# A change to a kernel

A Trainium2 kernel in Tile for eight cores. Each change is traced through the code before it is run; then its result is given, and at the end why.

## The inputs

From the reference program:

~~~python
D_MODEL = 1024
BATCH = 1
SEQ = 256
DEPTH = 1
N_HEADS_ATTN = 8
HEAD_DIM = 64
ROPE_DIM = HEAD_DIM // 4
ROPE_THETA = 500000.0
N_HEADS_IDX = 8
IDX_DIM = 64
TOPK_MAX = 256
Q_BLOCK = 128
N_POOL_GROUPS = 4
POOL_GROUP_DIM = 64
POOL_WINDOWS = (2, 4, 8, 16)
N_MEM = 256
N_HEADS_MEM = 4
N_BRANCHES = 3
N_EXPERTS = 32
TOP_K = 4
D_EXPERT = D_MODEL
SWIGLU_ALPHA = 1.702
SWIGLU_LIMIT = 7.0
MOE_BLOCK = 128
EPS = 1e-6
ATTN_W = N_HEADS_ATTN * HEAD_DIM
POOL_W = N_POOL_GROUPS * POOL_GROUP_DIM
MEM_W = N_HEADS_MEM * HEAD_DIM
IDXQ_W = N_HEADS_IDX * IDX_DIM
IN_SPLITS = (ATTN_W, ATTN_W, ATTN_W, IDXQ_W, IDX_DIM, N_HEADS_IDX, POOL_W, MEM_W)
IN_W = sum(IN_SPLITS)
kernel_name = "hybrid_dsa_pool_memory_moe_block"
_drawn_inputs = setup_float32
def setup_float32(seed: int = 0) -> dict:
    key = jax.random.key(0)
    ks = jax.random.split(key, 24)
    f32 = jnp.float32
    L = DEPTH
    def nrm(k, shape, fan_in):
        return jax.random.normal(k, shape, f32) * (fan_in ** -0.5)
    def gain(k, shape):
        return 1.0 + 0.05 * jax.random.normal(k, shape, f32)
    def bias(k, shape, s=0.02):
        return s * jax.random.normal(k, shape, f32)
    return {
        "x": jax.random.normal(ks[0], (BATCH, SEQ, D_MODEL), f32),
        "mem": jax.random.normal(ks[1], (BATCH, N_MEM, D_MODEL), f32),
        "norm_mix_g": gain(ks[2], (L, D_MODEL)),
        "w_in": nrm(ks[3], (L, D_MODEL, IN_W), D_MODEL),
        "w_gate": nrm(ks[4], (L, D_MODEL, N_BRANCHES * D_MODEL), D_MODEL),
        "b_gate": bias(ks[5], (L, N_BRANCHES * D_MODEL)),
        "w_proj_attn": nrm(ks[6], (L, ATTN_W, D_MODEL), ATTN_W),
        "w_proj_pool": nrm(ks[7], (L, POOL_W, D_MODEL), POOL_W),
        "w_proj_mem": nrm(ks[8], (L, MEM_W, D_MODEL), MEM_W),
        "pool_w_group": nrm(ks[9], (L, N_POOL_GROUPS, POOL_GROUP_DIM, POOL_GROUP_DIM), POOL_GROUP_DIM),
        "pool_scale": gain(ks[10], (L, POOL_W)),
        "mem_norm_g": gain(ks[11], (L, D_MODEL)),
        "w_mem_kv": nrm(ks[12], (L, D_MODEL, 2 * MEM_W), D_MODEL),
        "w_out": nrm(ks[13], (L, D_MODEL, D_MODEL), D_MODEL),
        "norm_ffn_g": gain(ks[14], (L, D_MODEL)),
        "w_router": nrm(ks[15], (L, D_MODEL, N_EXPERTS), D_MODEL),
        "b_router": bias(ks[16], (L, N_EXPERTS), 0.01),
        "w_up": nrm(ks[17], (L, N_EXPERTS, D_MODEL, 2 * D_EXPERT), D_MODEL),
        "b_up": bias(ks[18], (L, N_EXPERTS, 2 * D_EXPERT)),
        "w_down": nrm(ks[19], (L, N_EXPERTS, D_EXPERT, D_MODEL), D_EXPERT),
        "b_down": bias(ks[20], (L, N_EXPERTS, D_MODEL)),
        "norm_final_g": gain(ks[21], (D_MODEL,)),
    }
def setup_float32(seed=0):
    import zlib
    import numpy as np
    out = dict(_drawn_inputs(seed))
    spreads = {}
    factors = {'b_gate': 3.714, 'mem_norm_g': 3.436, 'b_up': 5.587, 'b_down': 6.378}
    for name, (base, spread) in spreads.items():
        noise = np.random.default_rng([zlib.crc32(name.encode()), seed]).standard_normal(out[name].shape)
        drawn = base * np.exp(spread * noise) if base else spread * noise
        out[name] = __import__('jax').numpy.asarray(drawn.astype(out[name].dtype))
    for name, factor in factors.items():
        out[name] = (out[name] * factor).astype(out[name].dtype)
    return out
def setup_inputs():
    return {k: jnp.asarray(v).astype(jnp.bfloat16) for k, v in setup_float32(0).items()}
~~~

## The kernel

This version passes the check below. Lines that stand in the diff are not repeated here, as marked.

~~~python
import numpy as np
import concourse.bass as bass
import concourse.tile as tile
from concourse import mybir
BF = mybir.dt.bfloat16
HF = mybir.dt.float16
F32 = mybir.dt.float32
ACT = mybir.ActivationFunctionType
OP = mybir.AluOpType
AX = mybir.AxisListType
C8 = ("core_a", "core_b", "hbm")
# ... lines 12 to 17 stand in the diff
        "w_proj_pool": (None, None, C8),
        "w_proj_mem": (None, None, C8),
        "w_out": (None, C8, None),
        "w_up": (None, C8, None, None),
        "b_up": (None, C8, None),
# ... lines 23 to 172 stand in the diff
    mm = nc.tensor.matmul
    ps1 = tc.alloc_tile_pool(name="ps1", bufs=1, space=bass.MemoryType.PSUM)
    def PM(shape, name, dt=F32):
        return ps1.tile(shape, dt, name=name, tag="m", bufs=6)
    def PT(shape, name, dt=HF):
        return ps1.tile(shape, dt, name=name, tag="t", bufs=2)
    def norm_T(src, g, name):
        ss = T([128, 2], F32, name + "ss")
        ms = T([128, 2], F32, name + "ms")
        rs = T([128, 2], F32, name + "rs")
        xn = T([128, 2, 1024], HF, name + "xn")
        xT = T([128, 8, 256], HF, name + "xT")
        for b in range(2):
            nc.scalar.activation(junk[:], src[:, b, :], ACT.Square, accum_out=ss[:, b : b + 1])
        nc.vector.tensor_scalar(ms[:], ss[:], 1.0 / 1024, EPS, op0=OP.mult, op1=OP.add)
        nc.gpsimd.tensor_tensor(rs[:], ms[:], mhalf[:], op=OP.pow)
        for b in range(2):
            nc.vector.tensor_scalar_mul(xn[:, b, :], src[:, b, :], rs[:, b : b + 1])
            pt = PT([128, 8, 128], "pt")
            xv = xn[:, b, :].rearrange("p (a c) -> p c a", c=8)
            for c in range(8):
                nc.tensor.transpose(pt[:, c, :], xv[:, c, :], ident)
            nc.vector.tensor_tensor(xT[:, :, b * 128 : b * 128 + 128], pt[:], g[:].unsqueeze(2).to_broadcast([128, 8, 128]), op=OP.mult)
        return xT
    xT = norm_T(xsb, gmix, "x")
    psA = PM([128, 2, 256], "psA")
    for g, w in enumerate((wA, wB)):
        for c in range(8):
            mm(psA[:, g, :], lhsT=w[:, c, :], rhs=xT[:, c, :], start=c == 0, stop=c == 7)
    raw = T([128, 2, 256], HF, "raw")
    nc.scalar.copy(raw[:], psA[:])
    psR = PM([128, 2, 256], "psR")
# ... lines 205 to 212 stand in the diff
    nc.vector.tensor_tensor(kik[:], t1[:, 1, :], t2[:, 1, :], op=OP.add)
    psV = PM([128, 2, 129], "psV")
    for b in range(2):
        for c in range(8):
            mm(psV[:, b, :], lhsT=xT[:, c, b * 128 : b * 128 + 128], rhs=wV[:, c, :], start=c == 0, stop=c == 7)
    iwf = T([128, 2], F32, "iwf")
    nc.vector.tensor_copy(iwf[:], psV[:, :, 128])
    vu = T([128, 2, 128], HF, "vu")
    nc.scalar.copy(vu[:], psV[:, :, 0:128])
    psS = PM([128, 2, 256], "psS")
    for b in range(2):
        mm(psS[:, b, :], lhsT=qiq[64:128, b * 128 : b * 128 + 128], rhs=kik[64:128, :].rearrange("p (b S i) -> p S b i", b=2, S=8), start=True, stop=True)
    scp = T([128, 2, 256], HF, "scp")
    for b in range(2):
        nc.vector.tensor_scalar(scp[:, b, :], psS[:, b, :], 0.0, iwf[:, b : b + 1], op0=OP.max, op1=OP.mult)
    scr = T([128, 2, 256], HF, "scr")
    send(scr[:], scp[:], rearrange="R (S i) b s -> S (R i) b s", sizes={"i": 16})
# ... lines 230 to 238 stand in the diff
    for _ in range(8):
# ... lines 240 to 246 stand in the diff
    send(mba[:], mkb[:], repeat="R (b i) s -> S (R i) b s", sizes={"i": 16})
    psQ = PM([64, 256], "psQ")
    for c in range(8):
# ... lines 250 to 266 stand in the diff
        mm(psK[:], lhsT=wmk[:, c, :], rhs=mT[:, c, :], start=c == 0, stop=c == 7)
    km = T([64, 256], HF, "km")
    nc.scalar.copy(km[:], psK[:])
    psVm = PM([128, 2, 32], "psVm")
    for b in range(2):
        for c in range(8):
            mm(psVm[:, b, :], lhsT=mT[:, c, b * 128 : b * 128 + 128], rhs=wmv[:, c, :], start=c == 0, stop=c == 7)
    vm = T([128, 2, 32], HF, "vm")
    nc.scalar.copy(vm[:], psVm[:])
    def softmax_T(psL, name):
        mx = T([128, 2], F32, name + "mx")
        nc.vector.reduce_max(mx[:], psL[:], axis=AX.X)
        nm = T([128, 2], F32, name + "nm")
        nc.vector.tensor_scalar(nm[:], mx[:], -0.125, None, op0=OP.mult)
        p = T([128, 2, 256], HF, name + "p")
        sm = T([128, 2], F32, name + "sm")
        for b in range(2):
            nc.scalar.activation(p[:, b, :], psL[:, b, :], ACT.Exp, bias=nm[:, b : b + 1], scale=0.125, accum_out=sm[:, b : b + 1])
        ri = T([128, 2], F32, name + "ri")
        nc.vector.reciprocal(ri[:], sm[:])
        for b in range(2):
            nc.vector.tensor_scalar_mul(p[:, b, :], p[:, b, :], ri[:, b : b + 1])
        pt = PT([128, 2, 256], "ptp")
        for s in range(2):
            for b in range(2):
                nc.tensor.transpose(pt[:, s, b * 128 : b * 128 + 128], p[:, b, s * 128 : s * 128 + 128], ident)
        pT = T([128, 2, 256], HF, name + "pT")
        nc.vector.tensor_copy(pT[:], pt[:])
        return pT
    psLm = PM([128, 2, 256], "psLm")
# ... lines 297 to 312 stand in the diff
    psL = PM([128, 2, 256], "psL")
    for b in range(2):
        mm(psL[:, b, :], lhsT=qiq[0:64, b * 128 : b * 128 + 128], rhs=kik[0:64, :], start=True, stop=False)
        mm(psL[:, b, :], lhsT=ident, rhs=mba[:, b, :], start=False, stop=True)
    pTa = softmax_T(psL, "sa")
    psY = PM([64, 256], "psY")
    for s in range(2):
# ... lines 320 to 331 stand in the diff
    nc.vector.scalar_tensor_tensor(m1[:], gt[:, 1, :], 1.0, psPP[0][:], op0=OP.add, op1=OP.mult)
# ... lines 333 to 340 stand in the diff
    hp = T([128, 2, 1024], HF, "hp", "A")
    for b in range(2):
        for f in range(2):
            psH = PM([128, 512], "psH")
            mm(psH[:], lhsT=mg[:, b * 128 : b * 128 + 128], rhs=wo[:, f * 512 : f * 512 + 512], start=True, stop=True)
            if f == 0:
                nc.scalar.mul(hp[:, b, 0:512], psH[:], 0.5)
            else:
                nc.vector.tensor_scalar_mul(hp[:, b, 512:1024], psH[:], 0.5)
    hr = T([128, 2, 1024], HF, "hr", "xxn")
    send(hr[:], hp[:], rearrange="R (S i) b f -> S (R i) b f", sizes={"i": 16})
    mfq = T([128, 128], F32, "mfq")
    nc.vector.tensor_copy(mfq[:], kk[:, KM : KM + 128])
    def fold(ps, r):
        for q in range(4):
            for b in range(2):
                mm(ps[32 * q : 32 * q + 32, :], lhsT=kk[:, KSEL + 32 * b : KSEL + 32 * b + 32], rhs=r[:, b, 256 * q : 256 * q + 256], start=b == 0, stop=b == 1)
    def row_rstd(h, PSP, name):
        ss = T([128, 1], F32, name + "ss")
        nc.scalar.activation(junk[:, 0:256], h[:], ACT.Square, accum_out=ss[:])
        psN = PSP([128, 1], name + "psN")
        mm(psN[:], lhsT=mfq[:], rhs=ss[:], start=True, stop=True)
        ms = T([128, 1], F32, name + "ms")
        nc.vector.tensor_scalar(ms[:], psN[:], 1.0 / 1024, EPS, op0=OP.mult, op1=OP.add)
        rs = T([128, 1], F32, name + "rs")
        nc.gpsimd.tensor_tensor(rs[:], ms[:], mhalf[:, 0:1], op=OP.pow)
        return rs
    psHs = PM([128, 256], "psHs")
    fold(psHs, hr)
    h = T([128, 256], F32, "h")
    nc.vector.tensor_tensor(h[:], psHs[:], xo[:], op=OP.add)
    rs2 = row_rstd(h, PM, "n2")
    xn2 = T([128, 256], HF, "xn2")
    nc.vector.scalar_tensor_tensor(xn2[:], h[:], rs2[:], g2[:], op0=OP.mult, op1=OP.mult)
    xall = T([128, 8, 256], HF, "xall", "C")
    send(xall[:], xn2[:], repeat="R (q i) f -> S (R i) q f", sizes={"i": 16})
    ptx = PT([128, 2, 128], "ptx")
    for k in range(2):
        nc.tensor.transpose(ptx[:, k, :], xn2[:, k * 128 : k * 128 + 128], ident)
# ... lines 380 to 386 stand in the diff
    lg = T([32, 32], F32, "lg")
    nc.vector.tensor_copy(lg[:], psLg[:])
    t8 = T([32, 8], F32, "t8")
    nc.vector.max(t8[:], lg[:])
    nv = T([32, 1], F32, "nv")
    nc.vector.tensor_scalar(nv[:], t8[:, 0:1], -1.0, None, op0=OP.mult)
    ex = T([32, 32], F32, "ex")
    nc.scalar.activation(ex[:], lg[:], ACT.Exp, bias=nv[:])
    gm = T([32, 32], F32, "gm")
    gs = T([32, 1], F32, "gs")
    nc.vector.scalar_tensor_tensor(gm[:], lg[:], t8[:, 3:4], ex[:], op0=OP.is_ge, op1=OP.mult, accum_out=gs[:])
    gi = T([32, 1], F32, "gi")
    nc.vector.reciprocal(gi[:], gs[:])
    gts = T([32, 32], F32, "gts")
    nc.vector.tensor_scalar_mul(gts[:], gm[:], gi[:])
    gl = T([128, 2, 4], F32, "gl")
    send(gl[:], gts[:], rearrange="R (b i) (S e) -> S (R i) b e", sizes={"i": 16})
    glb = T([128, 2, 4], HF, "glb")
    nc.vector.tensor_copy(glb[:], gl[:])
# ... lines 406 to 415 stand in the diff
    P = T([128, 8, CAP], HF, "P")
# ... lines 417 to 423 stand in the diff
        psX = PM([128, 2, 4 * CAP], "psX")
        for k in range(2):
            dc = dp * 2 + k
            for b in range(2):
                mm(psX[:, k, :], lhsT=xall[:, dp * 2 + b, k * 128 : k * 128 + 128], rhs=P[:, 4 * b : 4 * b + 4, :], start=b == 0, stop=b == 1)
        if dp % 2 == 0:
# ... lines 430 to 440 stand in the diff
        nc.tensor.transpose(pt4[:, b, :], glb[:, b, :], ident)
    gT4 = T([4, 2, 128], HF, "gT4")
    nc.vector.tensor_copy(gT4[:], pt4[:])
    ps1.release()
    ps2 = tc.alloc_tile_pool(name="ps2", bufs=1, space=bass.MemoryType.PSUM)
    accs = [[ps2.tile([128, 512], F32, name="acc%d%d" % (b, f)) for f in range(2)] for b in range(2)]
# ... lines 447 to 458 stand in the diff
        nc.vector.tensor_scalar(gS[:], pu[0][:], 7.0, None, op0=OP.min)
        th = T([128, 8, CAP], F32, "th%d" % e, ("wB", "wg1")[e % 2])
        nc.scalar.activation(th[:], gS[:], ACT.Tanh, scale=0.851)
        lt = T([128, 8, CAP], F32, "lt%d" % e, ("t1", "wg2")[e % 2])
        nc.vector.tensor_scalar(lt[:], pu[1][:], -7.0, 7.0, op0=OP.max, op1=OP.min)
# ... lines 464 to 482 stand in the diff
        nc.scalar.copy(mp[:, b, 512:1024], accs[b][1][:])
    ps2.release()
    ps3 = tc.alloc_tile_pool(name="ps3", bufs=1, space=bass.MemoryType.PSUM)
    mr = T([128, 2, 1024], HF, "mr", "xxn")
    send(mr[:], mp[:], rearrange="R (S i) b f -> S (R i) b f", sizes={"i": 16})
    psF = ps3.tile([128, 256], F32, name="psF")
    fold(psF, mr)
    hf = T([128, 256], F32, "hf")
    nc.vector.tensor_tensor(hf[:], psF[:], h[:], op=OP.add)
    rsf = row_rstd(hf, lambda s, n: ps3.tile(s, F32, name=n), "nf")
    of = T([128, 256], BF, "of")
    nc.vector.scalar_tensor_tensor(of[:], hf[:], rsf[:], gf[:], op0=OP.mult, op1=OP.mult)
    oall = T([128, 4, 2, 256], BF, "oall", "mxn")
    send(oall[:].rearrange("p q b f -> p (q b) f"), of[:], repeat="R (q i) f -> S (R i) q f", sizes={"i": 16})
    ov = outs[0][0].rearrange("(R b i) (q f) -> b q R i f", R=8, b=2, q=4)
    for b in range(2):
        for q in range(4):
            (nc.sync if b else nc.scalar).dma_start(out=ov[b, q], in_=oall[:, q, b, :])
    ps3.release()
    wp.release()
    sb.release()
~~~

## The check

Each version is built for the chip and then run in the instruction-level simulator with its race detector on. The run must end, and the outputs must be finite and agree with the reference within bounds. A version can fail by a data race, a semaphore race, a deadlock, NaN or inf, wrong values, a read of memory that it has not written, or a refusal by the build. The simulator fills memory that was never written with NaN and refuses most reads of bytes that still belong to an earlier tile. Tile gives a tile its slot at its first write; tiles of one tag take their slots in the order in which the code first writes them, while other ready work may be reordered; a deadlock over slots is found when the kernel is built.

## Change 1, to the kernel above

~~~diff
--- before.py
+++ after.py
@@ -12,6 +12,7 @@
 RG = [list(range(8))]
 EPS = 1e-6
 CAP = 64
+DEPTH = 4
 def input_shard_spec():
     return {
         "w_proj_attn": (None, None, C8),
@@ -23,150 +24,160 @@
         "w_down": (None, C8, None, None),
         "b_down": (None, C8, None),
     }
-def _core_consts():
-    t = np.arange(256)
-    inv = 500000.0 ** (-np.arange(8) / 8.0)
-    ang = t[None, :] * inv[:, None]
-    cos = np.ones((64, 256))
-    sin = np.zeros((64, 256))
-    cos[0:8], cos[8:16] = np.cos(ang), np.cos(ang)
-    sin[0:8], sin[8:16] = np.sin(ang), np.sin(ang)
-    tau = np.array([32 * S + 16 * b + i for b in range(2) for S in range(8) for i in range(16)])
-    cos = np.concatenate([cos, cos], 0)[:, tau]
-    sin = np.concatenate([sin, sin], 0)[:, tau]
-    out = np.zeros((8, 128, 1280))
-    for c in range(8):
-        w = (2, 4, 8, 16)[c // 2]
-        s = tau[:, None]
-        tt = tau[None, :]
-        lo = np.maximum(tt + 1 - w, 0)
-        B = ((s >= lo) & (s <= tt)) / (tt + 1 - lo) - (s == tt)
-        own = np.array([32 * c + 16 * b + i for b in range(2) for i in range(16)])
-        out[c, :, 0:256] = cos
-        out[c, :, 256:512] = sin
-        out[c, :, 512:768] = B[0:128]
-        out[c, :, 768:1024] = B[128:256]
-        out[c, 0:32, 1024:1280] = np.arange(256)[None, :] <= own[:, None]
+TAU = np.array([32 * S + 16 * b + i for b in range(2) for S in range(8) for i in range(16)])
+def _rope_consts():
+    ang = TAU[None, :] * (500000.0 ** (-np.arange(8) / 8.0))[:, None]
+    out = np.zeros((16, 2, 256))
+    out[0:8, 0], out[8:16, 0] = np.cos(ang), np.cos(ang)
+    out[0:8, 1], out[8:16, 1] = np.sin(ang), np.sin(ang)
     return out.astype(np.float16)
-KI, KR, KSEL, KM, KU, K1, KIO, KOH, KW = 0, 128, 256, 320, 448, 576, 832, 896, 1152
+def _pool_consts():
+    out = np.zeros((4, 128, 512))
+    s, t = TAU[:, None], TAU[None, :]
+    for g, w in enumerate((2, 4, 8, 16)):
+        lo = np.maximum(t + 1 - w, 0)
+        B = ((s >= lo) & (s <= t)) / (t + 1 - lo) - (s == t)
+        out[g] = np.concatenate([B[0:128], B[128:256]], 1)
+    return out.astype(np.float16)
+def _causal_consts():
+    own = np.arange(256).reshape(8, 32)
+    return (np.arange(256)[None, None, :] <= own[:, :, None]).astype(np.float16)
+KI, KR, KSEL, KM, KW = 0, 128, 256, 320, 448
 def _shared_consts():
     K = np.zeros((128, KW))
     p = np.arange(128)
     K[:, KI : KI + 128] = np.eye(128)
-    R = np.zeros((128, 128))
     for h in (0, 64):
         for m in range(8):
-            R[h + m + 8, h + m] = -1.0
-            R[h + m, h + m + 8] = 1.0
-    K[:, KR : KR + 128] = R
+            K[h + m + 8, KR + h + m] = -1.0
+            K[h + m, KR + h + m + 8] = 1.0
     for b in range(2):
         for i in range(16):
             K[p % 16 == i, KSEL + b * 32 + b * 16 + i] = 1.0
     K[:, KM : KM + 128] = (p[:, None] % 32) == (p[None, :] % 32)
-    K[:, KU : KU + 128] = p[:, None] < p[None, :]
-    K[:, K1 : K1 + 256] = 1.0
-    K[:, KIO : KIO + 64] = np.arange(64)[None, :]
-    for e in range(4):
-        K[e, KOH + 64 * e : KOH + 64 * e + 64] = 1.0
     return K.astype(np.float16)
 def kernel(tc, ins, outs):
     nc = tc.nc
-    cc_d = nc.inline_tensor(_core_consts(), name="core_consts")
     kk_d = nc.inline_tensor(_shared_consts(), name="shared_consts")
+    rope_d = nc.inline_tensor(_rope_consts(), name="rope_consts")
+    pool_d = nc.inline_tensor(_pool_consts(), name="pool_consts")
+    caus_d = nc.inline_tensor(_causal_consts(), name="causal_consts")
     pid = nc.sync.partition_id()
+    gpid = nc.gpsimd.partition_id()
     grp = pid // 2
-    half = pid % 2
     def send(dst, src, **kw):
         with tc.collective(replica_groups=RG, shared_outs=[dst], sems=1) as cc:
             (r,) = cc.sems
             cc.remote_dma_broadcast_einops(dst, src, remote_sem=r, **kw)
             cc.wait_inc(r, 16, acquire=[dst])
     sb = tc.alloc_tile_pool(name="sb", bufs=1)
-    wp = tc.alloc_tile_pool(name="wp", bufs=7)
+    wp = tc.alloc_tile_pool(name="wp", bufs=27)
     def T(shape, dt, name, tag=None):
         return sb.tile(shape, dt, name=name, tag=tag or name)
     ld = nc.sync.dma_start
     xsb = T([128, 2, 1024], BF, "xsb", "A")
     for b in range(2):
-        ld(out=xsb[:, b, :], in_=ins["x"][0].rearrange("(S b i) d -> b S i d", S=8, b=2)[b])
+        nc.scalar.dma_start(out=xsb[:, b, :], in_=ins["x"][0].rearrange("(S b i) d -> b S i d", S=8, b=2)[b])
+    gmix = T([128, 8], BF, "gmix")
+    nc.scalar.dma_start(out=gmix[:], in_=ins["norm_mix_g"][0].rearrange("(p c) -> p c", c=8))
     kk = T([128, KW], HF, "kk")
-    ld(out=kk[:], in_=kk_d[:, :])
+    nc.scalar.dma_start(out=kk[:], in_=kk_d[:, :])
     ident = kk[:, KI : KI + 128]
-    gmix = T([128, 8], BF, "gmix")
-    ld(out=gmix[:], in_=ins["norm_mix_g"][0].rearrange("(p c) -> p c", c=8))
+    cs = T([128, 2, 256], HF, "cs")
+    nc.vector.memset(cs[:, 0, :], 1.0)
+    nc.vector.memset(cs[:, 1, :], 0.0)
+    for o in (0, 64):
+        nc.gpsimd.dma_start(out=cs[o : o + 16], in_=rope_d[:, :, :])
     wi = ins["w_in"][0].rearrange("(p c) f -> p c f", c=8)
     wA = T([128, 8, 128], BF, "wA")
     wB = T([128, 8, 128], BF, "wB")
     wV = T([128, 8, 129], BF, "wV")
     wQ = T([128, 8, 64], BF, "wQ")
+    with nc.allow_non_contiguous_dma(reason="one column per core"):
+        nc.gpsimd.dma_start(out=wV[:, :, 128:129], in_=wi[:, :, bass.ds(gpid + 2112, 1)])
+    ld(out=wA[:, :, 64:128], in_=wi[:, :, bass.ds(pid * 64 + 1536, 64)])
+    ld(out=wB[:, :, 64:128], in_=wi[:, :, 2048:2112])
     ld(out=wA[:, :, 0:64], in_=wi[:, :, bass.ds(pid * 64, 64)])
-    ld(out=wA[:, :, 64:128], in_=wi[:, :, bass.ds(pid * 64 + 1536, 64)])
     ld(out=wB[:, :, 0:64], in_=wi[:, :, bass.ds(pid * 64 + 512, 64)])
-    ld(out=wB[:, :, 64:128], in_=wi[:, :, 2048:2112])
-    ccs = T([128, 1280], HF, "ccs")
-    ld(out=ccs[:], in_=cc_d[bass.ds(pid, 1)].rearrange("o p w -> p (o w)"))
-    with nc.allow_non_contiguous_dma(reason="one column per core"):
-        ld(out=wV[:, :, 128:129], in_=wi[:, :, bass.ds(pid + 2112, 1)])
+    c01 = T([32, 256], HF, "c01")
+    nc.gpsimd.dma_start(out=c01[:], in_=caus_d[bass.ds(gpid, 1)].rearrange("o p w -> p (o w)"))
     ld(out=wV[:, :, 0:64], in_=wi[:, :, bass.ds(pid * 64 + 1024, 64)])
     ld(out=wV[:, :, 64:128], in_=wi[:, :, bass.ds(grp * 64 + 2120, 64)])
-    ld(out=wQ[:], in_=wi[:, :, bass.ds(grp * 64 + 2376, 64)])
+    Bw = T([128, 512], HF, "Bw")
+    ld(out=Bw[:], in_=pool_d[bass.ds(grp, 1)].rearrange("o p w -> p (o w)"))
     msb = T([128, 2, 1024], BF, "msb", "C")
     ld(out=msb[:], in_=ins["mem"][0].rearrange("(b p) d -> p b d", p=128))
+    ld(out=wQ[:], in_=wi[:, :, bass.ds(grp * 64 + 2376, 64)])
     gmem = T([128, 8], BF, "gmem")
-    ld(out=gmem[:], in_=ins["mem_norm_g"][0].rearrange("(p c) -> p c", c=8))
+    nc.gpsimd.dma_start(out=gmem[:], in_=ins["mem_norm_g"][0].rearrange("(p c) -> p c", c=8))
     wkv = ins["w_mem_kv"][0].rearrange("(p c) f -> p c f", c=8)
     wmk = T([128, 8, 64], BF, "wmk")
     wmv = T([128, 8, 32], BF, "wmv")
     ld(out=wmk[:], in_=wkv[:, :, bass.ds(grp * 64, 64)])
     ld(out=wmv[:], in_=wkv[:, :, bass.ds(pid * 32 + 256, 32)])
     pwg = T([64, 32], BF, "pwg")
-    ld(out=pwg[:], in_=ins["pool_w_group"][0].rearrange("g c (h f) -> h g c f", h=2)[bass.ds(half, 1), bass.ds(grp, 1)].rearrange("a b c f -> c (a b f)"))
+    nc.gpsimd.dma_start(out=pwg[:], in_=ins["pool_w_group"][0].rearrange("g c (h f) -> h g c f", h=2)[bass.ds(gpid % 2, 1), bass.ds(gpid // 2, 1)].rearrange("a b c f -> c (a b f)"))
     psc = T([32, 1], BF, "psc")
     with nc.allow_non_contiguous_dma(reason="32 values"):
-        ld(out=psc[:], in_=ins["pool_scale"][0, bass.ds(pid * 32, 32)].unsqueeze(1))
+        nc.gpsimd.dma_start(out=psc[:], in_=ins["pool_scale"][0, bass.ds(gpid * 32, 32)].unsqueeze(1))
     wg = [T([128, 8, 128], BF, "wg%d" % k) for k in range(3)]
     wgv = ins["w_gate"][0].rearrange("(p c) f -> p c f", c=8)
-    bg = T([1, 3, 128], BF, "bg")
     for k in range(3):
         ld(out=wg[k][:], in_=wgv[:, :, bass.ds(pid * 128 + 1024 * k, 128)])
-        ld(out=bg[:, k, :], in_=ins["b_gate"][:, bass.ds(pid * 128 + 1024 * k, 128)])
-    wpa = T([64, 8, 128], BF, "wpa")
-    ld(out=wpa[:], in_=ins["w_proj_attn"][0].rearrange("(r p) f -> p r f", p=64))
-    wpm = T([64, 8, 128], BF, "wpm")
-    ld(out=wpm[0:32], in_=ins["w_proj_pool"][0].rearrange("(r p) f -> p r f", p=32))
-    ld(out=wpm[32:64], in_=ins["w_proj_mem"][0].rearrange("(r p) f -> p r f", p=32))
+    bg = T([1, 3, 128], BF, "bg")
+    nc.gpsimd.dma_start(out=bg[:], in_=ins["b_gate"].rearrange("o (k f) -> o k f", k=3)[:, :, bass.ds(gpid * 128, 128)])
+    wpa = T([128, 4, 128], BF, "wpa")
+    wpp = T([128, 4, 128], BF, "wpp")
+    ld(out=wpp[0:64], in_=ins["w_proj_pool"][0].rearrange("(p r) f -> p r f", r=4))
+    ld(out=wpp[64:128], in_=ins["w_proj_mem"][0].rearrange("(p r) f -> p r f", r=4))
+    ld(out=wpa[:], in_=ins["w_proj_attn"][0].rearrange("(p r) f -> p r f", r=4))
     wo = T([128, 1024], BF, "wo")
     ld(out=wo[:], in_=ins["w_out"][0])
     xo = T([128, 256], BF, "xo")
     g2 = T([128, 256], BF, "g2")
     gf = T([128, 256], BF, "gf")
-    for q in range(4):
-        ld(out=xo[32 * q : 32 * q + 32, :], in_=ins["x"][0, bass.ds(pid * 32, 32), 256 * q : 256 * q + 256])
-        ld(out=g2[32 * q : 32 * q + 32, :], in_=ins["norm_ffn_g"][0:1, 256 * q : 256 * q + 256].to_broadcast([32, 256]))
-        ld(out=gf[32 * q : 32 * q + 32, :], in_=ins["norm_final_g"][256 * q : 256 * q + 256].unsqueeze(0).to_broadcast([32, 256]))
+    nc.gpsimd.dma_start(out=xo[:], in_=ins["x"][0, bass.ds(gpid * 32, 32), :].rearrange("t (q f) -> q t f", q=4))
+    nc.gpsimd.dma_start(out=g2[:], in_=ins["norm_ffn_g"][0].rearrange("(q f) -> q f", q=4).unsqueeze(1).to_broadcast([4, 32, 256]))
+    nc.gpsimd.dma_start(out=gf[:], in_=ins["norm_final_g"].rearrange("(q f) -> q f", q=4).unsqueeze(1).to_broadcast([4, 32, 256]))
     wr = T([128, 8, 32], BF, "wr")
-    ld(out=wr[:], in_=ins["w_router"][0].rearrange("(c p) e -> p c e", p=128))
+    nc.gpsimd.dma_start(out=wr[:], in_=ins["w_router"][0].rearrange("(c p) e -> p c e", p=128))
     br = T([1, 32], BF, "br")
-    ld(out=br[:], in_=ins["b_router"][:, :])
+    nc.gpsimd.dma_start(out=br[:], in_=ins["b_router"][:, :])
     bu = T([4, 2048], BF, "bu")
-    ld(out=bu[:], in_=ins["b_up"][0])
+    nc.gpsimd.dma_start(out=bu[:], in_=ins["b_up"][0])
     bd = T([4, 1024], BF, "bd")
-    ld(out=bd[:], in_=ins["b_down"][0])
-    wus, wds = [], []
+    nc.gpsimd.dma_start(out=bd[:], in_=ins["b_down"][0])
+    wus, wds, hist = [], [], []
+    def paced(out, in_):
+        d = ld(out=out, in_=in_)
+        if len(hist) >= DEPTH:
+            tc.add_manual_dep(d.ins, hist[-DEPTH].ins.name, mybir.DependencyInfo(mybir.DependencyClass.Sync, mybir.DependencyReason.DATA), reason="pace")
+        hist.append(d)
     for e in range(4):
         wuv = ins["w_up"][0, e].rearrange("(c p) f -> p c f", p=128)
         wdv = ins["w_down"][0, e].rearrange("(c p) f -> p c f", p=128)
-        wu = []
-        for hh in range(2):
-            w = wp.tile([128, 4, 2048], BF, name="wu", tag="w")
-            for c in range(4):
-                ld(out=w[:, c, :], in_=wuv[:, 4 * hh + c, :])
-                wu.append(w[:, c, :])
-        w = wp.tile([128, 8, 1024], BF, name="wd", tag="w")
+        wu, wd = [], []
+        for c in range(8):
+            w = wp.tile([128, 2048], BF, name="wu", tag="w")
+            for k in range(2):
+                paced(w[:, 1024 * k : 1024 * k + 1024], wuv[:, c, 1024 * k : 1024 * k + 1024])
+            wu.append(w)
         for c in range(0, 8, 2):
-            ld(out=w[:, c : c + 2, :], in_=wdv[:, c : c + 2, :])
+            w = wp.tile([128, 2, 1024], BF, name="wd", tag="w")
+            for k in range(2):
+                paced(w[:, k, :], wdv[:, c + k, :])
+                wd.append(w[:, k, :])
         wus.append(wu)
-        wds.append(w)
+        wds.append(wd)
+    ones = T([128, 256], HF, "ones")
+    nc.gpsimd.memset(ones[:], 1.0)
+    iot = T([128, 256], HF, "iot")
+    nc.gpsimd.iota(iot[:], pattern=[[1, 256]], base=0, channel_multiplier=0, allow_small_or_imprecise_dtypes=True)
+    U = T([128, 128], HF, "U")
+    nc.gpsimd.affine_select(out=U[:], in_=ones[:, 0:128], compare_op=OP.is_gt, fill=0.0, base=0, pattern=[[1, 128]], channel_multiplier=-1)
+    oneh = T([4, 4, 192], HF, "oneh")
+    nc.gpsimd.memset(oneh[:], 1.0)
+    nc.gpsimd.affine_select(out=oneh[:], in_=oneh[:], compare_op=OP.is_equal, fill=0.0, base=0, pattern=[[1, 4], [0, 192]], channel_multiplier=-1)
     mhalf = T([128, 2], F32, "mhalf")
     nc.gpsimd.memset(mhalf[:], -0.5)
     junk = T([128, 1024], BF, "junk")
@@ -205,8 +216,8 @@
     mm(psR[:], lhsT=kk[:, KR : KR + 128], rhs=raw[:], start=True, stop=True)
     t1 = T([128, 2, 256], F32, "t1")
     t2 = T([128, 2, 256], F32, "t2")
-    nc.vector.tensor_tensor(t2[:], psA[:], ccs[:, 0:256].unsqueeze(1).to_broadcast([128, 2, 256]), op=OP.mult)
-    nc.vector.tensor_tensor(t1[:], psR[:], ccs[:, 256:512].unsqueeze(1).to_broadcast([128, 2, 256]), op=OP.mult)
+    nc.vector.tensor_tensor(t2[:], psA[:], cs[:, 0, :].unsqueeze(1).to_broadcast([128, 2, 256]), op=OP.mult)
+    nc.vector.tensor_tensor(t1[:], psR[:], cs[:, 1, :].unsqueeze(1).to_broadcast([128, 2, 256]), op=OP.mult)
     qiq = T([128, 256], HF, "qiq")
     kik = T([128, 256], HF, "kik")
     nc.vector.tensor_tensor(qiq[:], t1[:, 0, :], t2[:, 0, :], op=OP.add)
@@ -230,9 +241,8 @@
     psT = PM([32, 256], "psT")
     for b in range(2):
         mm(psT[:], lhsT=kk[:, KSEL + 32 * b : KSEL + 32 * b + 32], rhs=scr[:, b, :], start=b == 0, stop=b == 1)
-    c01 = ccs[0:32, 1024:1280]
     cneg = T([32, 256], F32, "cneg")
-    nc.vector.tensor_scalar(cneg[:], c01, 1.0, 1e30, op0=OP.subtract, op1=OP.mult)
+    nc.vector.tensor_scalar(cneg[:], c01[:], 1.0, 1e30, op0=OP.subtract, op1=OP.mult)
     tk = T([32, 256], F32, "tk")
     nc.vector.tensor_tensor(tk[:], psT[:], cneg[:], op=OP.add)
     m8 = T([32, 8], F32, "m8")
@@ -240,7 +250,7 @@
         nc.vector.max(m8[:], tk[:])
         nc.vector.match_replace(tk[:], m8[:], tk[:], -3e38)
     sel = T([32, 256], F32, "sel")
-    nc.vector.scalar_tensor_tensor(sel[:], tk[:], -2e38, c01, op0=OP.is_le, op1=OP.mult)
+    nc.vector.scalar_tensor_tensor(sel[:], tk[:], -2e38, c01[:], op0=OP.is_le, op1=OP.mult)
     mkb = T([32, 256], BF, "mkb")
     nc.vector.tensor_scalar(mkb[:].rearrange("p (b S i) -> p S b i", b=2, S=8), sel[:].rearrange("p (S b i) -> p S b i", b=2, S=8), 1.0, 1e30, op0=OP.subtract, op1=OP.mult)
     mba = T([128, 2, 256], BF, "mba")
@@ -250,17 +260,19 @@
         mm(psQ[:], lhsT=wQ[:, c, :], rhs=xT[:, c, :], start=c == 0, stop=c == 7)
     qm = T([64, 256], HF, "qm")
     nc.scalar.copy(qm[:], psQ[:])
-    ypm = T([64, 256], HF, "ypm")
+    yp = T([32, 256], HF, "yp")
+    ym = T([32, 256], HF, "ym")
+    yPM = T([128, 4, 256], HF, "yPM", "mxn")
     psP = PM([64, 256], "psP")
     for b in range(2):
-        mm(psP[:], lhsT=vu[:, b, 64:128], rhs=ccs[:, 512 + 256 * b : 768 + 256 * b], start=b == 0, stop=b == 1)
+        mm(psP[:], lhsT=vu[:, b, 64:128], rhs=Bw[:, 256 * b : 256 * b + 256], start=b == 0, stop=b == 1)
     pld = T([64, 256], HF, "pld")
     nc.scalar.copy(pld[:], psP[:])
     psM = PM([32, 256], "psM")
     mm(psM[:], lhsT=pwg[:], rhs=pld[:], start=True, stop=True)
     pscf = T([32, 1], F32, "pscf")
     nc.vector.tensor_copy(pscf[:], psc[:])
-    nc.vector.tensor_scalar_mul(ypm[0:32, :], psM[:], pscf[:])
+    nc.vector.tensor_scalar_mul(yp[:], psM[:], pscf[:])
     mT = norm_T(msb, gmem, "m")
     psK = PM([64, 256], "psK")
     for c in range(8):
@@ -297,16 +309,16 @@
     for b in range(2):
         mm(psLm[:, b, :], lhsT=qm[:, b * 128 : b * 128 + 128], rhs=km[:], start=True, stop=True)
     pTm = softmax_T(psLm, "sm")
-    psYm = PM([64, 256], "psYm")
+    psYm = PM([32, 256], "psYm")
     for s in range(2):
-        mm(psYm[32:64, :], lhsT=vm[:, s, :], rhs=pTm[:, s, :], start=s == 0, stop=s == 1)
-    nc.vector.tensor_copy(ypm[32:64, :], psYm[32:64, :])
-    yPM = T([64, 8, 256], HF, "yPM", "mxn")
-    send(yPM[:], ypm[:], repeat="R p f -> S p R f")
+        mm(psYm[:], lhsT=vm[:, s, :], rhs=pTm[:, s, :], start=s == 0, stop=s == 1)
+    nc.vector.tensor_copy(ym[:], psYm[:])
+    send(yPM[0:64], yp[:], repeat="R (a r) f -> S (R a) r f", sizes={"r": 4})
+    send(yPM[64:128], ym[:], repeat="R (a r) f -> S (R a) r f", sizes={"r": 4})
     gt = T([128, 3, 256], HF, "gt")
     for k in range(3):
         psG = PM([128, 256], "psG")
-        mm(psG[:], lhsT=bg[0:1, k, :], rhs=kk[0:1, K1 : K1 + 256], start=True, stop=False)
+        mm(psG[:], lhsT=bg[0:1, k, :], rhs=ones[0:1, :], start=True, stop=False)
         for c in range(8):
             mm(psG[:], lhsT=wg[k][:, c, :], rhs=xT[:, c, :], start=False, stop=c == 7)
         nc.scalar.activation(gt[:, k, :], psG[:], ACT.Tanh, scale=0.5)
@@ -320,12 +332,12 @@
         mm(psY[:], lhsT=vu[:, s, 0:64], rhs=pTa[:, s, :], start=s == 0, stop=s == 1)
     ya = T([64, 256], HF, "ya")
     nc.vector.tensor_copy(ya[:], psY[:])
-    yA = T([64, 8, 256], HF, "yA", "C")
-    send(yA[:], ya[:], repeat="R p f -> S p R f")
+    yA = T([128, 4, 256], HF, "yA", "C")
+    send(yA[:], ya[:], repeat="R (a r) f -> S (R a) r f", sizes={"r": 4})
     psPP = [PM([128, 256], "psPP%d" % k) for k in range(2)]
     for k in range(2):
-        for r in range(8):
-            mm(psPP[k][:], lhsT=wpm[32 * k : 32 * k + 32, r, :], rhs=yPM[32 * k : 32 * k + 32, r, :], start=r == 0, stop=r == 7)
+        for r in range(4):
+            mm(psPP[k][:], lhsT=wpp[64 * k : 64 * k + 64, r, :], rhs=yPM[64 * k : 64 * k + 64, r, :], start=r == 0, stop=r == 3)
     m1 = T([128, 256], F32, "m1")
     m2 = T([128, 256], F32, "m2")
     m0 = T([128, 256], F32, "m0")
@@ -333,8 +345,8 @@
     nc.vector.scalar_tensor_tensor(m2[:], gt[:, 2, :], 1.0, psPP[1][:], op0=OP.add, op1=OP.mult)
     nc.vector.tensor_tensor(m1[:], m1[:], m2[:], op=OP.add)
     psPA = PM([128, 256], "psPA")
-    for r in range(8):
-        mm(psPA[:], lhsT=wpa[:, r, :], rhs=yA[:, r, :], start=r == 0, stop=r == 7)
+    for r in range(4):
+        mm(psPA[:], lhsT=wpa[:, r, :], rhs=yA[:, r, :], start=r == 0, stop=r == 3)
     nc.vector.scalar_tensor_tensor(m0[:], gt[:, 0, :], 1.0, psPA[:], op0=OP.add, op1=OP.mult)
     mg = T([128, 256], HF, "mg")
     nc.vector.tensor_tensor(mg[:], m0[:], m1[:], op=OP.add)
@@ -380,7 +392,7 @@
     xT2 = T([128, 2, 128], HF, "xT2")
     nc.vector.tensor_copy(xT2[:], ptx[:])
     psLg = PM([32, 32], "psLg")
-    mm(psLg[:], lhsT=kk[0:1, K1 : K1 + 32], rhs=br[:], start=True, stop=False)
+    mm(psLg[:], lhsT=ones[0:1, 0:32], rhs=br[:], start=True, stop=False)
     for q in range(4):
         for k in range(2):
             mm(psLg[:], lhsT=xT2[:, k, 32 * q : 32 * q + 32], rhs=wr[:, 2 * q + k, :], start=False, stop=(q == 3 and k == 1))
@@ -406,10 +418,9 @@
     mk = T([128, 2, 4], HF, "mk")
     nc.vector.tensor_scalar(mk[:], gl[:], 0.0, None, op0=OP.is_gt)
     psPos = PM([128, 2, 4], "psPos")
-    U = kk[:, KU : KU + 128]
-    mm(psPos[:, 0, :], lhsT=U, rhs=mk[:, 0, :], start=True, stop=True)
-    mm(psPos[:, 1, :], lhsT=kk[:, K1 : K1 + 128], rhs=mk[:, 0, :], start=True, stop=False)
-    mm(psPos[:, 1, :], lhsT=U, rhs=mk[:, 1, :], start=False, stop=True)
+    mm(psPos[:, 0, :], lhsT=U[:], rhs=mk[:, 0, :], start=True, stop=True)
+    mm(psPos[:, 1, :], lhsT=ones[:, 0:128], rhs=mk[:, 0, :], start=True, stop=False)
+    mm(psPos[:, 1, :], lhsT=U[:], rhs=mk[:, 1, :], start=False, stop=True)
     pos = T([128, 2, 4], F32, "pos")
     nc.vector.tensor_scalar(pos[:], mk[:], -1000.0, 1000.0, op0=OP.mult, op1=OP.add)
     nc.vector.tensor_tensor(pos[:], pos[:], psPos[:], op=OP.add)
@@ -417,7 +428,7 @@
     G = T([128, 8, CAP], HF, "G")
     posv = pos[:].rearrange("p b e -> p (b e)").unsqueeze(2).to_broadcast([128, 8, CAP])
     glv = gl[:].rearrange("p b e -> p (b e)").unsqueeze(2).to_broadcast([128, 8, CAP])
-    nc.vector.tensor_tensor(P[:], kk[:, KIO : KIO + CAP].unsqueeze(1).to_broadcast([128, 8, CAP]), posv, op=OP.is_equal)
+    nc.vector.tensor_tensor(P[:], iot[:, 0:CAP].unsqueeze(1).to_broadcast([128, 8, CAP]), posv, op=OP.is_equal)
     nc.vector.tensor_tensor(G[:], P[:], glv, op=OP.mult)
     xg = T([128, 8, 4 * CAP], HF, "xg", "mxT")
     for dp in range(4):
@@ -430,11 +441,12 @@
             nc.scalar.copy(xg[:, 2 * dp : 2 * dp + 2, :], psX[:])
         else:
             nc.vector.tensor_copy(xg[:, 2 * dp : 2 * dp + 2, :], psX[:])
-    ptg = PT([128, 2, 256], "ptg")
-    for pr in range(2):
+    ptg = PT([128, 4, 256], "ptg")
+    for e in range(4):
         for b in range(2):
-            nc.tensor.transpose(ptg[:, pr, b * 128 : b * 128 + 128], G[:, 4 * b + 2 * pr : 4 * b + 2 * pr + 2, :].rearrange("p e s -> p (e s)"), ident)
-    GT = T([128, 2, 256], HF, "GT")
+            for o in (0, 64):
+                nc.tensor.transpose(ptg[o : o + 64, e, b * 128 : b * 128 + 128], G[:, 4 * b + e, :], ident)
+    GT = T([128, 4, 256], HF, "GT")
     nc.scalar.mul(GT[:], ptg[:], 0.5)
     pt4 = PT([4, 2, 128], "pt4")
     for b in range(2):
@@ -447,12 +459,11 @@
     for b in range(2):
         for f in range(2):
             mm(accs[b][f][:], lhsT=gT4[:, b, :], rhs=bd[:, f * 512 : f * 512 + 512], start=True, stop=False)
-    ysb = None
     for e in range(4):
         pu = [ps2.tile([128, 8, CAP], F32, name="pu%d" % k, tag="pu%d" % k) for k in range(2)]
         for j in range(16):
             o = pu[j // 8][:, j % 8, :]
-            mm(o, lhsT=bu[:, j * 128 : j * 128 + 128], rhs=kk[0:4, KOH + 64 * e : KOH + 64 * e + CAP], start=True, stop=False)
+            mm(o, lhsT=bu[:, j * 128 : j * 128 + 128], rhs=oneh[:, e, 0:CAP], start=True, stop=False)
             for c in range(8):
                 mm(o, lhsT=wus[e][c][:, j * 128 : j * 128 + 128], rhs=xg[:, c, e * CAP : e * CAP + CAP], start=False, stop=c == 7)
         gS = T([128, 8, CAP], F32, "gS%d" % e, ("wA", "wg0")[e % 2])
@@ -464,19 +475,17 @@
         nc.vector.scalar_tensor_tensor(lt[:], lt[:], 1.0, gS[:], op0=OP.add, op1=OP.mult)
         aT = T([128, 8, CAP], HF, "aT%d" % e, ("smp", "sap")[e % 2])
         nc.vector.scalar_tensor_tensor(aT[:], th[:], 1.0, lt[:], op0=OP.add, op1=OP.mult)
-        if e % 2 == 0:
-            py = [ps2.tile([128, 512], F32, name="py%d" % f, tag="py%d" % f) for f in range(2)]
-            ysb = T([128, 1024], HF, "ysb%d" % e, ("t2", "wpa")[e // 2])
-        po = 64 * (e % 2)
-        for f in range(2):
-            for j in range(8):
-                mm(py[f][po : po + 64, :], lhsT=aT[:, j, :], rhs=wds[e][:, j, f * 512 : f * 512 + 512], start=j == 0, stop=j == 7)
-        nc.vector.tensor_copy(ysb[po : po + 64, 0:512], py[0][po : po + 64, :])
-        nc.scalar.copy(ysb[po : po + 64, 512:1024], py[1][po : po + 64, :])
-        if e % 2 == 1:
-            for b in range(2):
-                for f in range(2):
-                    mm(accs[b][f][:], lhsT=GT[:, e // 2, b * 128 : b * 128 + 128], rhs=ysb[:, f * 512 : f * 512 + 512], start=False, stop=e == 3)
+        py = [ps2.tile([128, 512], F32, name="py%d" % f, tag="py%d" % f) for f in range(2)]
+        ysb = T([128, 1024], HF, "ysb%d" % e, ("t2", "junk")[e % 2])
+        for j in range(0, 8, 2):
+            for f in range(2):
+                for o in range(2):
+                    mm(py[f][64 * o : 64 * o + 64, :], lhsT=aT[:, j + o, :], rhs=wds[e][j + o][:, f * 512 : f * 512 + 512], start=j == 0, stop=j == 6)
+        nc.vector.tensor_copy(ysb[:, 0:512], py[0][:])
+        nc.scalar.copy(ysb[:, 512:1024], py[1][:])
+        for b in range(2):
+            for f in range(2):
+                mm(accs[b][f][:], lhsT=GT[:, e, b * 128 : b * 128 + 128], rhs=ysb[:, f * 512 : f * 512 + 512], start=False, stop=e == 3)
     mp = T([128, 2, 1024], HF, "mp", "A")
     for b in range(2):
         nc.vector.tensor_copy(mp[:, b, 0:512], accs[b][0][:])
~~~

### Trace

1. Inventory, in diff order.
   - Constants: `core_consts` becomes rope, pool and causal tables; `KW` drops from 1152 to 448; `DEPTH = 4` is added.
   - Pool `wp`: `bufs` 7 to 27, tiles [128, 2048] BF instead of 16 KiB ones.
   - Loads spread over the sync, scalar and gpsimd queues; new tiles `cs`, `c01`, `Bw`, `wpp`; `wpa` reshaped; `paced` adds manual edges.
   - GpSimd builds `ones`, `iot`, `U`, `oneh`.
   - `cs`, `c01` and `Bw` replace `ccs` at its readers.
   - `ypm` splits into `yp` and `ym`; `yPM` (tag "mxn") is filled by two sends; `yA` becomes [128, 4, 256]; the projections run 4 matmuls each.
   - Bias, position and one-hot operands are renamed.
   - `ptg` and `GT` become [128, 4, 256].
   - The down projection splits even and odd j over column halves; `ysb` is made per expert with tags `("t2", "junk")[e % 2]`.

2. Tables. `rope_consts` is (16, 2, 256), and `cs[o : o + 16]` fills partitions 0-15 and 64-79 after memsets to 1.0 and 0.0, which are the old values elsewhere. `own.reshape(8, 32)` gives 32c + row, equal to the old 32c + 16b + i. `out[g]` puts B[0:128] at columns 0-255 and B[128:256] after, and the reader takes `Bw[:, 256 * b : 256 * b + 256]`. All three agree with the old `ccs`.

3. Space in bytes per partition. `wp`: 7 × 16384 = 114688 before, 27 × 4096 = 110592 after, so -4096. Additions: ones 512, iot 512, U 256, oneh 1536, cs 1024, c01 512, Bw 1024, wpp 1024, yp 512, ym 512, GT +1024, total 8448. Removals: ccs 2560, kk 1408, wpa 1024, wpm 2048, ypm 512, wp 4096, total 11648. The sum falls by 3200, so space is no obstacle.

4. GpSimd constants. `U`: the expression is column - p, kept where greater than 0, thus p < column as before. `oneh`: e - p equal to 0 leaves row e for index e; `oneh[:, e, 0:CAP]` is [4, 64], against `bu` with 4 partitions. `iot` holds 0-255, exact in fp16. All lie in SBUF, which GpSimd can reach.

5. Can the paced loads block? Each expert makes 12 tiles, so four make 48 over 27 slots. Tile 27 (expert 2, c = 3) needs tile 0, which expert 0's up matmuls finish reading. `paced` names `hist[-DEPTH]`, always an earlier load: trip 0 adds no edge, trip 4 points at trip 0, and trip 95 at trip 91. Read as "this load after that one", the edges only point backwards. That closes provided the first argument is the dependent, as the signature with a name for the other side suggests.

6. `yPM` is created before `norm_T(msb, gmem, "m")`, whose `mxn` uses the same tag. Does that reverse the slots? A slot is given at first write: `mxn` is written inside `norm_T`, while `yPM` is first written by `send(yPM[0:64], ...)` later. `mxn` is read only by its transposes, so it can be released first. No cycle here.

7. Send layout. `yp` row 4a + r of core R lands at partition 8R + a, index r: global row 32R + 4a + r = 4(8R + a) + r. `wpp` with `(p r) f`, r=4 holds row 4p + r, so they match. For `ya`: 64R + 4a + r = 4(16R + a) + r, matching `wpa`. The Trainium skill's DMA page warns against a non-leading SBUF dim that steps partitions; how the send helper cuts `(a r)` into transfers is not printed, so nothing is concluded from it.

8. Down projection values. `py[f][0:64]` sums j = 0, 2, 4, 6 and `[64:128]` sums j = 1, 3, 5, 7. Each half is a full group with start at j = 0 and stop at j = 6; the halves occupy different quadrants, which the Trainium skill's PSUM page treats as independent zero regions. `GT` carries G transposed in both halves, so the 128-row contraction adds even and odd parts. `ptg` is 4 × 256 × 2 = 2048 bytes, exactly a bank. The values hold.

9. Tags of `ysb`. Expert 0 takes "t2", expert 1 "junk", expert 2 "t2", expert 3 "junk". Tile `t2` is [128, 2, 256] F32, 2048 bytes, last read when `qiq` and `kik` are formed, so expert 0 gets its slot. `ysb0` is last read by expert 0's `accs` matmuls, so expert 2 follows.

10. Who still uses tile `junk`? It is created once: `junk = T([128, 1024], BF, "junk")` in `sb`, with `bufs=1`. Its accessors are the Square activations in `norm_T` and, in `row_rstd`, `nc.scalar.activation(junk[:, 0:256], h[:], ACT.Square, accum_out=ss[:])`. `row_rstd` is called twice: `rs2 = row_rstd(h, PM, "n2")` before the experts, and `rsf = row_rstd(hf, lambda ...)` after them, tagged "nf". Is `junk` rebound in between? The expert and evacuation lines stand in the diff and only pass the string "junk" as a tag; the name still denotes the first tile.

11. Trace the slot. Tile `junk` is released only after all its accessors, the last being the "nf" activation. `ysb1` is first written by `nc.vector.tensor_copy(ysb[:, 0:512], py[0][:])` at e = 1 and needs the sole "junk" slot, so it waits for that release.

12. Trace the other direction. The "nf" activation reads `hf`, which reads `psF`, written by `fold(psF, mr)`. `mr` comes from the send of `mp`, and `mp` is copied from `accs`, whose groups end with `stop=e == 3` and include `rhs=ysb[:, f * 512 : f * 512 + 512]` at e = 1. So "nf" needs `ysb1`, and `ysb1` needs "nf" done: a cycle.

13. Could another order escape? The "nf" write cannot move ahead, since its input `hf` is a true data dependence. A second slot does not exist with `bufs=1`. In the old code the tags were `("t2", "wpa")`, and `wpa` had no reader after the projections, so this cycle is new and certain on every schedule.

14. Weighing: constants, space, layouts and accumulation check out; the edge direction and the send splitting rest on unprinted behaviour. The one certain fault is the "junk" slot cycle, met when slots are allotted at build. The forecast is a deadlock found by the build: expert 1's `ysb` waits for a tile whose last use depends on it.

Verdict before the run: it deadlocks (chance of passing: 3 in 100).

### Result

The version deadlocked.

~~~text
concourse.bass_interp.DeadlockException: Deadlock detected!
Tile ysb1_1163 (needed by I-1180, InstTensorCopy from kernel.py::484) is waiting for a slot of tag 'junk' of pool 'sb' (bufs=1); all of that tag's slots are held by junk_328.
Tile py0_1341 (needed by I-1344, InstMatmult from kernel.py::483) is waiting for a slot of tag 'py0' (without tag= or offset=, a tile's tag is its name) of pool 'ps2' (bufs=1); all of that tag's slots are held by py0_1161.
Tile py1_1342 (needed by I-1346, InstMatmult from kernel.py::483) is waiting for a slot of tag 'py1' (without tag= or offset=, a tile's tag is its name) of pool 'ps2' (bufs=1); all of that tag's slots are held by py1_1162.
If the tiles on a line above must be live at the same time, raise bufs= for their tag or give some of them another tag.
Core 0, ins I-1182, InstMatmult from kernel.py::488 deadlocked waiting for instruction I-1180, InstTensorCopy from kernel.py::484 to complete in instruction I-1182
Core 0, ins I-1183, InstMatmult from kernel.py::488 deadlocked waiting for instruction I-1181, InstTensorCopy from kernel.py::485 to complete in instruction I-1183
Core 0, ins I-1184, InstMatmult from kernel.py::488 deadlocked waiting for instruction I-1180, InstTensorCopy from kernel.py::484 to complete in instruction I-1184
Core 0, ins I-1185, InstMatmult from kernel.py::488 deadlocked waiting for instruction I-1181, InstTensorCopy from kernel.py::485 to complete in instruction I-1185
Core 0, ins I-1345, InstMatmult from kernel.py::483 deadlocked waiting for instruction I-1344, InstMatmult from kernel.py::483 to start in instruction I-1345
Core 0, ins I-1347, InstMatmult from kernel.py::483 deadlocked waiting for instruction I-1346, InstMatmult from kernel.py::483 to start in instruction I-1347
Core 0, ins I-1349, InstMatmult from kernel.py::483 deadlocked waiting for instruction I-1348, InstMatmu
~~~

## Trying a fix

Steps 10 to 12 found this fault: `ysb1_1163`, needed by I-1180, wants the only 'junk' slot held by `junk_328`. The `py0_1341` and `py1_1342` lines follow from it. Tag "wV" frees a slot after `psV` and has 2064 bytes, enough for 2048.

~~~diff
--- before.py
+++ after.py
@@ -477,5 +477,5 @@
         nc.vector.scalar_tensor_tensor(aT[:], th[:], 1.0, lt[:], op0=OP.add, op1=OP.mult)
         py = [ps2.tile([128, 512], F32, name="py%d" % f, tag="py%d" % f) for f in range(2)]
-        ysb = T([128, 1024], HF, "ysb%d" % e, ("t2", "junk")[e % 2])
+        ysb = T([128, 1024], HF, "ysb%d" % e, ("t2", "wV")[e % 2])
         for j in range(0, 8, 2):
             for f in range(2):
~~~

`wV` is read only by the `psV` matmuls, which depend on no expert, so `ysb1` gets its slot; `ysb3` waits only for expert 1's `accs` matmuls. The space total stays, as 2048 bytes fit in 2064. The `junk` tile remains free for the last norm. The remaining risk is a race or wrong values hidden by the deadlock, in the paced loads or the two sends into `yPM`; that risk looks moderate. Chance of passing: 83 in 100.

The patched version passed the check.

The run confirms that the "junk" cycle was the only fault the check finds here; the patched version was not run on a chip. The patch cures it without added order: odd and even experts still alternate between two slots, and no part of the change is given up. Another place to mend is `row_rstd`, where a scratch tile of its own, 512 bytes, would also break the cycle.

## Why change 1 failed

The rule is that a slot is free only after every accessor of its tile, in helper calls too. The message bears it out: it names `junk_328` as still holding every slot of the tag. That a tile takes its slot at its first write is stated under the check. Before the change the tags were `("t2", "wpa")[e // 2]`, and both older tiles had their last readers ahead of the experts.

The build stops while the instructions are being ordered, so no program exists and nothing reaches a chip.

The trace in hindsight. Steps 10 to 13 decided it: they follow the slot of `junk` to the "nf" call and back through `accs`.

Step 10's list of accessors is complete: every line left out of the listing stands in the diff, and none of them reads or writes tile `junk`. The cycle needs just the "nf" access.

Recounted: the space sums of step 3 (8448 added, 11648 removed), 48 tiles over 27 slots, and 96 paced loads hold.

The patched version keeps the `paced` edges of step 5 and the send split of step 7, so its pass settles for the simulator that neither blocks the run nor spoils its values. Step 7 left its point open on an unprinted helper; step 5 rested on a signature.

To carry over. When a tile is given the tag of an older tile in a one-slot pool, find every use of the older tile anywhere in the kernel, calls of helper functions included, and check that none of them depends on the new tile.
